# A change to a kernel

A Trainium2 kernel in raw Bass. Each change is traced through the code before it is run; then its result is given, and at the end why.

## The inputs

From the reference program:

~~~python
D_MODEL = 1024
BATCH = 1
SEQ = 256
DEPTH = 2
DEC_BATCH = 1
DEC_SEQ = 256
PAST_LEN = 128
GRID_W = 64
Q_BLOCK = 128
ROPE_THETA = 10000.0
EPS = 1e-6
N_HEADS_A = 8
N_KV_HEADS_A = 2
HEAD_DIM_A = 64
N_HEADS_B = 8
QK_NOPE_DIM = 64
QK_ROPE_DIM = 32
V_DIM_B = 64
Q_LORA = 256
KV_LORA = 128
WIDTH_A = N_HEADS_A * HEAD_DIM_A
WIDTH_B = N_HEADS_B * V_DIM_B
D_MIX = WIDTH_A + WIDTH_B
KV_WIDTH_A = N_KV_HEADS_A * HEAD_DIM_A
D_IN = WIDTH_A + 2 * KV_WIDTH_A + Q_LORA + KV_LORA + QK_ROPE_DIM
D_FF = 2816
CONV_W = 3
N_MOD = 6
kernel_name = "hybrid_gqa_mla_convffn_encoder"
_drawn_inputs = setup_inputs
def setup_inputs(seed: int = 0) -> dict:
    key = jax.random.key(seed)
    ks = jax.random.split(key, 24)
    f32 = jnp.float32
    def nrm(k, shape, scale):
        return jax.random.normal(k, shape, f32) * scale
    def gain(k, shape):
        return 1.0 + 0.02 * jax.random.normal(k, shape, f32)
    return {
        "x_prompt": nrm(ks[0], (BATCH, SEQ, D_MODEL), 1.0),
        "x_sample": nrm(ks[1], (DEC_BATCH, DEC_SEQ, D_MODEL), 1.0),
        "c_prompt": nrm(ks[2], (BATCH, D_MODEL), 1.0),
        "c_sample": nrm(ks[3], (DEC_BATCH, D_MODEL), 1.0),
        "w_ada": nrm(ks[4], (DEPTH, D_MODEL, N_MOD * D_MODEL), 0.02),
        "b_ada": nrm(ks[5], (DEPTH, N_MOD * D_MODEL), 0.01),
        "g_attn": gain(ks[6], (DEPTH, D_MODEL)),
        "w_in": nrm(ks[7], (DEPTH, D_MODEL, D_IN), D_MODEL ** -0.5),
        "g_q_a": gain(ks[8], (DEPTH, HEAD_DIM_A)),
        "g_k_a": gain(ks[9], (DEPTH, HEAD_DIM_A)),
        "g_cq": gain(ks[10], (DEPTH, Q_LORA)),
        "w_uq": nrm(ks[11], (DEPTH, Q_LORA, N_HEADS_B * (QK_NOPE_DIM + QK_ROPE_DIM)), Q_LORA ** -0.5),
        "g_ckv": gain(ks[12], (DEPTH, KV_LORA)),
        "w_ukv": nrm(ks[13], (DEPTH, KV_LORA, N_HEADS_B * (QK_NOPE_DIM + V_DIM_B)), KV_LORA ** -0.5),
        "g_out_a": gain(ks[14], (DEPTH, WIDTH_A)),
        "g_out_b": gain(ks[15], (DEPTH, WIDTH_B)),
        "w_o": nrm(ks[16], (DEPTH, D_MIX, D_MODEL), D_MIX ** -0.5),
        "g_ffn": gain(ks[17], (DEPTH, D_MODEL)),
        "w_up": nrm(ks[18], (DEPTH, D_MODEL, 2 * D_FF), D_MODEL ** -0.5),
        "conv_w": nrm(ks[19], (DEPTH, CONV_W, 2 * D_FF), CONV_W ** -0.5),
        "conv_b": nrm(ks[20], (DEPTH, 2 * D_FF), 0.01),
        "w_down": nrm(ks[21], (DEPTH, D_FF, D_MODEL), D_FF ** -0.5),
        "g_final": gain(ks[22], (D_MODEL,)),
    }
def setup_inputs(seed=0):
    import zlib
    import numpy as np
    out = dict(_drawn_inputs(seed))
    spreads = {}
    factors = {'g_attn': 8.0,
     'g_q_a': 8.0,
     'g_k_a': 8.0,
     'g_cq': 8.0,
     'g_ckv': 6.842,
     'g_out_a': 7.082,
     'g_out_b': 7.209,
     'g_ffn': 5.532,
     'conv_b': 8.0,
     'g_final': 2.821}
    for name, (base, spread) in spreads.items():
        noise = np.random.default_rng([zlib.crc32(name.encode()), seed]).standard_normal(out[name].shape)
        drawn = base * np.exp(spread * noise) if base else spread * noise
        out[name] = __import__('jax').numpy.asarray(drawn.astype(out[name].dtype))
    for name, factor in factors.items():
        out[name] = (out[name] * factor).astype(out[name].dtype)
    return out
~~~

## The kernel

This version passes the check below. Parts that the changes do not touch are left out, as marked.

~~~python
from contextlib import ExitStack
import concourse.bass as bass
import numpy as np
from concourse import mybir
F32 = mybir.dt.float32
F32R = mybir.dt.float32r
ALU = mybir.AluOpType
ACT = mybir.ActivationFunctionType
AX_X = mybir.AxisListType.X
P = 128
D_MODEL = 1024
DEPTH = 2
SEQ = 256
NSEQ = 2
T = NSEQ * SEQ
TT = T // P
KD = D_MODEL // P
GRID_W = 64
THETA = 10000.0
EPS = 1e-6
HEADS = 8
HD = 64
KV_HEADS = 2
NOPE = 64
ROT = 32
QK_B = NOPE + ROT
Q_LORA = 256
KV_LORA = 128
D_FF = 2816
FT = D_FF // P
N_MOD = 6
C_CQ = 0
C_CKV = C_CQ + Q_LORA
C_KR = C_CKV + KV_LORA
C_Q = C_KR + ROT
C_K = C_Q + HEADS * HD
C_V = C_K + KV_HEADS * HD
D_IN = C_V + KV_HEADS * HD
CHUNKS = [(C_CQ, 256), (C_CKV, 160), (C_Q, 256), (C_Q + 256, 256), (C_K, 256)]
SLOT = 1024
RING = 4
GROUPS = [8, 8, 6]
S_IN = 0
S_UQ = S_IN + 2 * len(CHUNKS)
S_UKV = S_UQ + 4
S_WO = S_UKV + 2
S_FFN = S_WO + KD
S_UP, S_DOWN = [], []
_at = S_FFN
for _n in GROUPS:
    S_UP.append(_at)
    S_DOWN.append(_at + 2 * _n)
    _at += 2 * _n + KD
SLOTS = _at
ROUNDS = SLOTS // RING
assert SLOTS % RING == 0 and sum(GROUPS) == FT
PC_GATTN = 0
PC_GFFN = PC_GATTN + KD
PC_GOUT = PC_GFFN + KD
PC_GCQ = PC_GOUT + KD
PC_GCKV = PC_GCQ + 2
PC_BADA = PC_GCKV + 1
PC_CW = PC_BADA + N_MOD * KD
PC_CB = PC_CW + 3 * 2 * FT
NPC = PC_CB + 2 * FT
SHIFT_A, SCALE_A, GATE_A, SHIFT_F, SCALE_F, GATE_F = range(N_MOD)
UNITS = [("a", s, p + 4 * g, g == 0) for s in range(NSEQ) for p in range(4) for g in range(2)]
UNITS += [("b", s, h, True) for s in range(NSEQ) for h in range(HEADS)]
NU = len(UNITS)
QK_BLOCKS = [(0, 0, 4), (0, 4, 4), (1, 8, 2)]
ORDER = [(0, SCALE_A), (0, GATE_A), (0, SHIFT_F), (0, SCALE_F), (0, GATE_F),
         (1, SHIFT_A), (1, SCALE_A), (1, GATE_A), (1, SHIFT_F), (1, SCALE_F), (1, GATE_F)]
ADA_NUMBER = {v: n for n, v in enumerate(ORDER)}
ADA_RING = 4
def ada_plan():
    plan = [(("in", 0), 4, 2), (("in", 1), 8, 1), (("in", 2), 9, 1)]
    plan += [(("unit", i), S_WO - 1, 1) for i in range(1, 27, 3)]
    plan += [(("wo", m), S_WO + m, n) for m, n in enumerate([2, 1, 2, 1, 2, 1, 1, 1])]
    ups = [[1] * 8, [2, 1, 2, 1, 2, 1, 2, 1], [2, 2, 2, 2, 2, 1]]
    downs = [[0, 1, 1, 1, 1, 1, 1, 0], [0, 1, 1, 1, 1, 1, 1, 0], [0, 1, 1, 0, 1, 1, 1, 0]]
    for g in range(len(GROUPS)):
        plan += [(("up", g, i), S_UP[g] + 2 * i, n) for i, n in enumerate(ups[g])]
        plan += [(("down", g, m), S_DOWN[g] + m, n) for m, n in enumerate(downs[g])]
    plan = [((0,) + key, at, n) for key, at, n in plan]
    plan += [((1, "up", 0, i), SLOTS + S_UP[0] + 2 * i, 1) for i in range(GROUPS[0])]
    return plan
ADA_PLAN = ada_plan()
ADA_TAKES = {key: n for key, _, n in ADA_PLAN}
ADA_SLOT_AT = [0] * KD + [at for _, at, n in ADA_PLAN for _ in range(n)]
N_ADA = KD * len(ORDER)
assert len(ADA_SLOT_AT) == N_ADA, len(ADA_SLOT_AT)
AHEAD = 2 * RING
ADA_BEHIND = [ADA_SLOT_AT[k - ADA_RING] + (AHEAD if k >= KD + ADA_RING else RING - 1) for k in range(KD, N_ADA)]
LAST_BEFORE_WO = S_WO + 2 * RING - 2
ADA_BEHIND = [LAST_BEFORE_WO if a < S_WO + AHEAD and ADA_SLOT_AT[k + KD - ADA_RING] == S_WO - 1 else a
              for k, a in enumerate(ADA_BEHIND)]
ADA_BEHIND = [max(ADA_BEHIND[:k + 1]) for k in range(len(ADA_BEHIND))]
assert ADA_BEHIND[-1] < DEPTH * SLOTS
LAG_P, LAG_O = 2, 3
NORM_WARM = 14
WARM_UP = {-1: 14, 0: 12, 1: 8, 2: 6}
STATS_AT_UNIT = {12: (0, 0), 20: (0, 1), 28: (1, 0)}
NORM_A_AT = 24
def plan_banks(L, count):
    use = {}
    def take(key, bank):
        use[key] = (bank, count[bank])
        count[bank] += 1
    take("norm1", 6)
    take("rstd1", 6)
    for c in range(len(CHUNKS)):
        for t in range(TT):
            take(("proj", c, t), t)
    for j in range(3):
        take(("lat", j), 4 + j)
    for s in range(4):
        for t in range(TT):
            take(("uq", s, t), t)
    for s in range(2):
        for t in range(TT):
            take(("ukv", s, t), t)
    take("kat", 7)
    pairs = 0
    for i in range(-1, NU + LAG_O):
        if i + 1 < NU and UNITS[i + 1][3]:
            take(("qt", i + 1), 4 + pairs % 2)
            pairs += 1
        if 0 <= i < NU:
            take(("s", i), i % 3)
        if 0 <= i - LAG_P < NU:
            take(("pt", i - LAG_P), 3)
        if 0 <= i - LAG_O < NU:
            take(("o", i - LAG_O), 6 + (i - LAG_O) % 2)
    for k in range(KD):
        take(("ot", k), k % 4)
    for m in range(KD):
        take(("wo", m), 4 + m % 2)
    take("norm2", 6)
    take("rstd2", 6)
    for g, n in enumerate(GROUPS):
        for i in range(n):
            take(("up", g, i, 0), 2 * (i % 2))
# ... lines 143 to 146 left out
USES = [1, 1, 0, 0, 0, 0, 0, 1]
USE = [plan_banks(L, USES) for L in range(DEPTH)]
def encoder_kernel(nc, x_t, c_t, c_rows, w_slots, shift_slots, ada_slots, params, g_qk, g_fin, tables, ident_d, y_t):
    ctx = ExitStack()
    with ctx:
        base = [16512]
        def sem(name):
            return ctx.enter_context(nc.semaphore(name))
        def put(name, shape, dt=F32, at=None):
            size = 4 * int(np.prod(shape[1:]))
            if at is None:
                at = base[0]
                base[0] += (size + 31) // 32 * 32
            return nc.alloc_sbuf_tensor_at(name, shape, dt, offset=at)
# ... lines 161 to 166 left out
        a_lo = put("a_lo", [P, 8, T], F32R)
        w_raw = put("w_raw", [P, RING, SLOT])
        w_hi = put("w_hi", [P, RING, SLOT], F32R)
        w_lo = put("w_lo", [P, RING, SLOT], F32R)
        ada_raw = put("ada_raw", [P, 4, SLOT])
        c_all = put("c_all", [P, NSEQ, SLOT])
        ada_prod = put("ada_prod", [P, SLOT])
# ... lines 174 to 201 left out
        assert base[0] <= nc.sbuf_usable_end, base[0]
        qb = put("qb", [P, TT, HEADS, QK_B], at=at_h)
        shift0 = put("shift0", [P, KD, SLOT], at=at_h)
        kb = put("kb", [P, TT, HEADS, QK_B], at=at_h + 12288)
        vb = put("vb", [P, TT, HEADS * HD], at=at_h + 24576)
        ct_hi = put("ct_hi", [P, 3, T], F32R, at=at_act)
        ct_lo = put("ct_lo", [P, 3, T], F32R, at=at_act + 6144)
        prob = put("prob", [P, 3, 2, SEQ], at=at_act + 2048)
        prob_t = put("prob_t", [P, 2, 2, SEQ], at=at_act + 16384)
        qk_t = put("qk_t", [P, 2, T], at=at_act + 20480)
        ka_t = put("ka_t", [P, T], at=at_act + 24576)
        qa_t = put("qa_t", [P, 2, 2, SEQ], at=at_act + 12288)
        qb_tmp = put("qb_tmp", [P, TT, HEADS, ROT], at=at_act + 26624)
        junk_o = put("junk_o", [P, 512], at=at_act)
        shift_row = put("shift_row", [NSEQ, SLOT], at=at_o)
        xn = put("xn", [P, 2, T], at=at_o)
        hf = put("hf", [P, 2, T], at=at_o + 4096)
        sq_x = put("sq_x", [P, 2, T], at=at_o + 10240)
        sq_qk = put("sq_qk", [P, TT, 4 * HD], at=at_o)
        rope_tmp = put("rope_tmp", [P, TT, 4 * HD], at=at_o + 4096)
        junk = put("junk", [P, 512], at=at_o + 14336)
        u_sb = put("u_sb", [P, 2, 2, T], at=at_proj)
        sil = put("sil", [P, 2, T], at=at_proj + 8192)
        af = put("af", [P, 2, T], at=at_proj + 12288)
        ps = ctx.enter_context(nc.psum_tensor("ps", [P, 8, 512], F32))
        def qk_stat(r, h0, nh):
            return st_qk[:, r, :].rearrange("p (t h) -> p t h", t=TT)[:, :, h0:h0 + nh]
        cos_a = tab[:, 0, 0:2 * HD].rearrange("p (e d) -> p e d", e=2)
        sin_a = tab[:, 1, 0:2 * HD].rearrange("p (e d) -> p e d", e=2)
        cos_b = tab[:, 0, 2 * HD:].rearrange("p (e d) -> p e d", e=2)
        sin_b = tab[:, 1, 2 * HD:].rearrange("p (e d) -> p e d", e=2)
        c_landed = sem("c_landed")
        shift0_landed = [sem(f"shift0_landed{k}") for k in range(2)]
        row_ready = sem("row_ready")
        loaded = sem("loaded")
        raw_landed = [sem(f"raw_landed{j}") for j in range(RING)]
        raw_free = sem("raw_free")
        hi_done = sem("hi_done")
        split_done = sem("split_done")
        slot_free = sem("slot_free")
        ada_landed = [sem(f"ada_landed{j}") for j in range(4)]
        ada_used = sem("ada_used")
        mod_ready = sem("mod_ready")
        c_ready = sem("c_ready")
        c_rows_ready = sem("c_rows_ready")
        full = [sem(f"bank_full{b}") for b in range(8)]
        free = [sem(f"bank_free{b}") for b in range(8)]
        const_ready = sem("const_ready")
        ssum_ready = sem("ssum_ready")
        rstd_ready = sem("rstd_ready")
        root_ready = sem("root_ready")
        xn_ready = sem("xn_ready")
        h_hi_ready = sem("h_hi_ready")
        h_ready = sem("h_ready")
        sq_q = sem("sq_q")
        lat_sq = sem("lat_sq")
        lat_ready = sem("lat_ready")
        ct_hi_ready = sem("ct_hi_ready")
        ct_ready = sem("ct_ready")
        qk_sq = sem("qk_sq")
        qk_ms = sem("qk_ms")
        qk_root = sem("qk_root")
        qk_ready = sem("qk_ready")
        kr_ready = sem("kr_ready")
        ka_ready = sem("ka_ready")
        b_ready = sem("b_ready")
        qt_ready = sem("qt_ready")
        max_ready = sem("max_ready")
        exp_ready = sem("exp_ready")
        pt_ready = sem("pt_ready")
        o_root = sem("o_root")
        o_ready = sem("o_ready")
        ot_hi_ready = sem("ot_hi_ready")
        ot_ready = sem("ot_ready")
        x_upd = sem("x_upd")
        sq_ready = sem("sq_ready")
        mid_tap = sem("mid_tap")
        taps_done = sem("taps_done")
        sil_ready = sem("sil_ready")
        af_ready = sem("af_ready")
        a_hi_ready = sem("a_hi_ready")
        a_ready = sem("a_ready")
        y_done = sem("y_done")
        stored = sem("stored")
        def bank(key):
            return USE[0][key][0]
        def n_use(L, key):
            return USE[L][key][1]
        def wait_full(eng, L, key, plus=0):
            eng.wait_ge(full[bank(key)], n_use(L, key) + 1 + plus)
        def wait_free(eng, L, key, plus=0):
            n = n_use(L, key) + plus
            if type(n) is not int or n > 0:
                eng.wait_ge(free[bank(key)], n)
        def rot_view(ap, f):
            return ap.rearrange("p t (s f d) -> p t s f d", s=2, f=2)[:, :, :, f, :]
        block = ctx.enter_context(nc.Block())
        N_LOADS = 7
        @block.sync
        def _(sp):
            def load_ada(n_vec, kt):
                sp.wait_ge(ada_used, 8 * n_vec + kt + 1)
                sp.dma_start(ada_raw[:, kt % 4, :], ada_slots[8 * n_vec + kt]).then_inc(ada_landed[kt % 4], 16)
            def load_slot(n):
                j = n % RING
                sp.wait_ge(raw_free, n + 1)
                sp.dma_start(w_raw[:, j, :], w_slots[n]).then_inc(raw_landed[j], 16)
            sp.dma_start(cact[:], c_t).then_inc(c_landed, 16)
            sp.dma_start(c_all[:], c_rows).then_inc(c_landed, 16)
            for half in range(2):
                for kt in range(2):
                    load_ada(0, 4 * half + kt)
                sp.dma_start(shift0[:, 4 * half:4 * half + 4, :],
                             shift_slots[4 * half:4 * half + 4].rearrange("k p n -> p k n")
                             ).then_inc(shift0_landed[half], 16)
                for kt in range(2, 4):
                    load_ada(0, 4 * half + kt)
                sp.dma_start(x[:, 4 * half:4 * half + 4, :], x_t[:, 4 * half:4 * half + 4, :]).then_inc(loaded, 16)
            sp.dma_start(par[:], params).then_inc(loaded, 16)
            sp.dma_start(gqk[:], g_qk).then_inc(loaded, 16)
            sp.dma_start(gfin[:], g_fin).then_inc(loaded, 16)
            sp.dma_start(tab[:], tables).then_inc(loaded, 16)
            sp.dma_start(ident[:], ident_d).then_inc(loaded, 16)
            for n in range(DEPTH * SLOTS):
                load_slot(n)
                for k in range(KD, N_ADA):
                    if ADA_BEHIND[k - KD] == n:
                        load_ada(k // KD, k % KD)
            for k in range(KD):
                sp.wait_ge(y_done, k + 1)
                sp.dma_start(y_t[:, k, :], x[:, k, :]).then_inc(stored, 16)
            sp.wait_ge(stored, 16 * KD)
        @block.gpsimd
        def _(pool):
            nc.gpsimd.memset(ones[:], 1.0)
            nc.gpsimd.memset(eps[:], EPS)
            nc.gpsimd.drain()
            pool.sem_inc(const_ready, 1)
            pool.sem_inc(raw_free, RING)
            pool.wait_ge(c_ready, 1)
            def lo_slot(j, n):
                pool.wait_ge(hi_done, n + 1)
                nc.gpsimd.tensor_tensor(w_lo[:, j, :], w_raw[:, j, :], w_hi[:, j, :].bitcast(F32), ALU.subtract)
                nc.gpsimd.drain()
                pool.sem_inc(raw_free, 1)
                pool.sem_inc(split_done, 1)
            def lo_rounds(L, r0, r1):
                with pool.Fori(0, r1 - r0) as r:
                    for j in range(RING):
                        lo_slot(j, RING * r + (L * SLOTS + RING * r0 + j))
            for L in range(DEPTH):
                lo_rounds(L, 0, S_WO // RING)
                for s in range(S_WO, S_WO + 3):
                    lo_slot(s % RING, L * SLOTS + s)
                pool.wait_ge(kr_ready, L + 1)
                wait_b = ("uq", 3, TT - 1)
                pool.wait_ge(free[bank(wait_b)], n_use(L, wait_b) + 1)
                for t in range(TT):
                    for f in range(2):
                        nc.gpsimd.tensor_tensor(rot_view(qb_tmp[:, t], f), rot_view(qb[:, t, :, NOPE:], 1 - f),
                                                rot_view(sin_b[:, t % 2:t % 2 + 1, :], f).broadcast_to(
                                                    [P, HEADS, 2, ROT // 4]), ALU.mult)
                nc.gpsimd.drain()
                for t in range(TT):
                    nc.gpsimd.tensor_tensor(qb[:, t, :, NOPE:], qb[:, t, :, NOPE:],
                                            cos_b[:, t % 2:t % 2 + 1, :].broadcast_to([P, HEADS, ROT]), ALU.mult)
                    nc.gpsimd.tensor_copy(kb[:, t, :, NOPE:], kr_rot[:, t:t + 1, :].broadcast_to([P, HEADS, ROT]))
                nc.gpsimd.drain()
                nc.gpsimd.tensor_tensor(qb[:, :, :, NOPE:], qb[:, :, :, NOPE:], qb_tmp[:], ALU.add)
                nc.gpsimd.drain()
                pool.sem_inc(b_ready, 1)
                lo_slot((S_WO + 3) % RING, L * SLOTS + S_WO + 3)
                lo_rounds(L, S_WO // RING + 1, ROUNDS)
        @block.tensor
        def _(pe):
            mm = nc.tensor.matmul
            pe.sem_inc(slot_free, RING - 1)
            def slot(L, s):
                pe.wait_ge(split_done, L * SLOTS + s + 1)
                return s % RING
            def product(out, stat, mov, first, last, release=0):
                hh = mm(out, stat[0], mov[0], start=first, stop=False)
                hl = mm(out, stat[0], mov[1], start=False, stop=False)
                if release >= 1:
                    hh.then_inc(slot_free, 1)
                if release >= 2:
                    hl.then_inc(slot_free, 1)
                return mm(out, stat[1], mov[0], start=False, stop=last)
            def keep_warm(b, count):
                for _ in range(count):
                    mm(ps[:, b, 0:P], ones[:], ones[:], start=True, stop=True)
            def norm_sums(L, half):
                n = 2 * L + half
                last_norm = L == DEPTH
                next_key = None if last_norm else [("proj", 0, 0), ("up", 0, 0, 0)][half]
                used = USES[6] if last_norm else n_use(L, f"norm{half + 1}")
                pe.wait_ge(ssum_ready, n + 1)
                if used > 0:
                    pe.wait_ge(free[6], used)
                for t in range(TT):
                    last = mm(ps[:, 6, t:t + 1], ssum[:, t * P:t * P + P], ones[:, 0:1], start=True, stop=True)
                last.then_inc(full[6], 1)
                pe.wait_ge(free[6], used + 1)
                pe.wait_ge(rstd_ready, n + 1)
                for t in range(TT):
                    last = mm(ps[:, 6, t * P:t * P + P], rstd[:, t:t + 1].broadcast_to([P, P]), ident[:], start=True, stop=True)
                last.then_inc(full[6], 1)
                if next_key:
                    wait_free(pe, L, next_key)
                    keep_warm(bank(next_key), NORM_WARM)
            def output_transposes(L, k):
                pe.wait_ge(o_ready, 2 * L + k // 4 + 1)
                wait_free(pe, L, ("ot", k))
                for t in range(TT):
                    last = nc.tensor.transpose(ps[:, k % 4, t * P:t * P + P], o_sb[:, t, k * P:k * P + P], ident[:])
                last.then_inc(full[k % 4], 1)
            def out_tile(L, m, ks, release):
                j = slot(L, S_WO + m)
                if 0 in ks:
                    wait_free(pe, L, ("wo", m))
                for k in ks:
                    pe.wait_ge(ot_ready, KD * L + k + 1)
                    last = product(ps[:, 4 + m % 2, :], [r[:, j, k * P:k * P + P] for r in (w_hi, w_lo)],
                                   [r[:, k, :] for r in (h_hi, h_lo)], k == 0, k == KD - 1, release * int(k == ks[0]))
                if KD - 1 in ks:
                    last.then_inc(full[4 + m % 2], 1)
# ... lines 428 to 456 left out
            for L in range(DEPTH):
                norm_sums(L, 0)
                for c, (col, width) in enumerate(CHUNKS):
                    if c == len(CHUNKS) - 1:
                        pe.wait_ge(lat_ready, L + 1)
# ... lines 462 to 467 left out
                    def part(k, t, first, last, release=0):
                        j = halves[k // 4]
                        w = [r[:, j, (k % 4) * width:(k % 4 + 1) * width] for r in (w_hi, w_lo)]
                        st = [r[:, k, t * P:t * P + P] for r in (h_hi, h_lo)]
                        return product(ps[:, t, 0:width], st, w, first, last, release)
                    if c == 0:
                        for k in range(KD):
# ... lines 475 to 477 left out
                            for t in range(TT):
                                if k == 0:
                                    wait_free(pe, L, ("proj", c, t))
                                last = part(k, t, k == 0, k == KD - 1, int(k == 0 and t == 0))
                                if k == KD - 1:
                                    last.then_inc(full[t], 1)
                    else:
                        for t in range(TT):
                            wait_free(pe, L, ("proj", c, t))
                            for k in range(KD):
                                if t == 0 and k % 4 == 0:
                                    halves[k // 4] = slot(L, S_IN + 2 * c + k // 4)
                                last = part(k, t, k == 0, k == KD - 1, 2 * int(k == 0 and t == 0))
                            last.then_inc(full[t], 1)
                width = 2 * QK_B
                for s in range(4):
# ... lines 494 to 496 left out
                    for t in range(TT):
                        wait_free(pe, L, ("uq", s, t))
                        for k in range(2):
                            last = product(ps[:, t, 0:width], [r[:, k, t * P:t * P + P] for r in (ct_hi, ct_lo)],
                                           [r[:, j, k * width:(k + 1) * width] for r in (w_hi, w_lo)], k == 0, k == 1,
                                           (1 + int(s == 0)) * int(k == 0 and t == 0))
                        last.then_inc(full[t], 1)
                pe.wait_ge(ct_ready, 3 * L + 3)
# ... lines 505 to 515 left out
                for i in range(-1, NU + LAG_O):
                    if i + 1 < NU and UNITS[i + 1][3]:
                        group, s, h, _ = UNITS[i + 1]
                        b = bank(("qt", i + 1))
                        wait_free(pe, L, ("qt", i + 1))
                        if group == "b" and UNITS[i][0] == "a":
                            pe.wait_ge(b_ready, L + 1)
                        for q in range(2):
                            if group == "a":
                                last = nc.tensor.transpose(ps[:, b, q * P:q * P + P],
                                                           proj[:, 2 * s + q, C_Q + h * P:C_Q + h * P + P], ident[:])
                            else:
                                nc.tensor.transpose(ps[0:QK_B, b, q * P:q * P + P], qb[:, 2 * s + q, h, :], ident[:])
                                last = nc.tensor.transpose(ps[0:QK_B, b, SEQ + q * P:SEQ + q * P + P],
# ... lines 530 to 534 left out
                    if 0 <= i < NU:
# ... lines 536 to 541 left out
                        for q in range(2):
                            if group == "a":
                                st, mv = qa_t[:, buf, h // 4, q * P:q * P + P], ka_t[:, s * SEQ:(s + 1) * SEQ]
                            else:
                                st, mv = qk_t[0:QK_B, buf, q * P:q * P + P], qk_t[0:QK_B, buf, SEQ:2 * SEQ]
                            last = mm(ps[:, i % 3, q * SEQ:(q + 1) * SEQ], st, mv, start=True, stop=True)
# ... lines 548 to 558 left out
                    if 0 <= i - LAG_O < NU:
# ... lines 560 to 564 left out
                        for q in range(2):
                            for k in range(2):
                                if group == "a":
                                    v = proj[:, 2 * s + k, C_V + HD * (h // 4):C_V + HD * (h // 4) + HD]
                                else:
                                    v = vb[:, 2 * s + k, h * HD:(h + 1) * HD]
                                last = mm(ps[:, b, q * HD:(q + 1) * HD], prob_t[:, u % 2, k, q * P:q * P + P], v,
# ... lines 572 to 585 left out
                norm_sums(L, 1)
                for g, n in enumerate(GROUPS):
                    peeled = 0
                    if g == 0:
                        peeled = 1
                        for k in range(KD):
                            pe.wait_ge(h_ready, 16 * L + 8 + k + 1)
                            for j in range(2):
# ... lines 594 to 597 left out
                                last = product(ps[:, bank(key), :], [r[:, j, k * P:k * P + P] for r in (w_hi, w_lo)],
                                               [r[:, k, :] for r in (h_hi, h_lo)], k == 0, k == KD - 1,
                                               int((k == 0 and j == 0) or (k == KD - 1 and j > 0)))
                                if k == KD - 1:
                                    last.then_inc(full[bank(key)], 1)
                        for j in range(2, RING):
                            key = ("up", 0, 1, j - 2)
                            slot(L, S_UP[0] + j)
# ... lines 606 to 609 left out
                            last.then_inc(full[bank(key)], 1)
                    with pe.Fori(peeled, n // 2) as it:
                        for e in range(2):
                            for half in range(2):
                                key = ("up", g, e, half)
                                pe.wait_ge(split_done, 4 * it + (L * SLOTS + S_UP[g] + 2 * e + half + 1))
                                wait_free(pe, L, key, it)
                                j = (S_UP[g] + 2 * e + half) % RING
                                for k in range(KD):
                                    last = product(ps[:, bank(key), :],
# ... lines 620 to 630 left out
        def _(act):
            A = nc.scalar.activation
            prepared = [0]
            def prepare(func):
                n = prepared[0]
                prepared[0] += 1
                A(unread[:, n:n + 1], eps[:], func)
            def root_of_norm(n_full, n):
                act.wait_ge(full[6], n_full)
                A(root[:], ps[:, 6, 0:TT], ACT.Sqrt, bias=eps[:], scale=1.0 / D_MODEL)
                nc.scalar.drain()
                act.sem_inc(free[6], 1)
                act.sem_inc(root_ready, 1)
            def make_h(L, half):
                sh, sc = (SHIFT_A, SCALE_A) if half == 0 else (SHIFT_F, SCALE_F)
                act.wait_ge(mod_ready, max(ADA_NUMBER[(L, sc)], ADA_NUMBER.get((L, sh), 0)) + 2)
                for k in range(KD):
# ... lines 648 to 657 left out
            def square_x(k, n):
                A(sq_x[:, n % 2, :], x[:, k, :], ACT.Square).then_inc(sq_ready, 1)
            def hi_slot(j, n, landed):
                act.wait_ge(slot_free, n + 1)
                act.wait_ge(raw_landed[j], landed)
                nc.scalar.copy(w_hi[:, j, :], w_raw[:, j, :]).then_inc(hi_done, 1)
            def split_hi(L, s):
                n = L * SLOTS + s
                if n < DEPTH * SLOTS:
                    hi_slot(n % RING, n, 16 * (n // RING + 1))
            def stats(g, s):
                for t in (2 * s, 2 * s + 1):
                    A(junk_o[:], o_sb[:, t, 512 * g:512 * g + 512], ACT.Square, scale=512 ** -0.5,
                      accum_out=st_o[:, 0, 2 * t + g:2 * t + g + 1])
                    nc.scalar.drain()
            def group_root(g):
                A(st_o[:, 1, g::2], st_o[:, 0, g::2], ACT.Sqrt, bias=eps[:]).then_inc(o_root, 1)
            def output_hi(L, k):
                wait_full(act, L, ("ot", k))
                A(h_hi[:, k, :], ps[:, k % 4, :], ACT.Identity,
                  scale=par[:, L, PC_GOUT + k:PC_GOUT + k + 1]).then_inc(ot_hi_ready, 1)
# ... lines 679 to 696 left out
            for L in range(DEPTH):
                root_of_norm(n_use(L, "norm1") + 1, 2 * L)
                make_h(L, 0)
                split_hi(L, 3)
                for c, (col, width) in enumerate(CHUNKS):
                    for t in range(TT):
                        wait_full(act, L, ("proj", c, t))
# ... lines 704 to 739 left out
                for s in range(2):
                    for t in range(TT):
                        wait_full(act, L, ("ukv", s, t))
                        if s == 0:
                            nc.scalar.copy(kb[:, t, :, 0:NOPE],
                                           ps[:, t, :].rearrange("p (h d) -> p h d", h=HEADS)).then_inc(free[t], 1)
                        else:
                            nc.scalar.copy(vb[:, t, :], ps[:, t, :]).then_inc(free[t], 1)
                    if s == 0:
# ... lines 749 to 755 left out
                for i in range(-1, NU):
                    if i + 1 < NU and UNITS[i + 1][3]:
                        u = i + 1
                        b, buf = bank(("qt", u)), QT_BUF(u)
                        wait_full(act, L, ("qt", u))
                        last_reader = QT_LAST_READER(u)
                        if last_reader is not None:
                            wait_full(act, L, ("s", last_reader))
                        if UNITS[u][0] == "a":
                            for g in range(KV_HEADS):
                                nc.scalar.copy(qa_t[64 * g:64 * g + 64, buf, g, :], ps[64 * g:64 * g + 64, b, 0:SEQ])
                        else:
                            nc.scalar.copy(qk_t[0:QK_B, buf, :], ps[0:QK_B, b, :])
                        nc.scalar.drain()
                        act.sem_inc(free[b], 1)
                        act.sem_inc(qt_ready, 1)
                    if i >= 0:
                        d = HD if UNITS[i][0] == "a" else QK_B
                        act.wait_ge(max_ready, L * NU + i + 1)
                        if i >= 3:
# ... lines 776 to 795 left out
                for k in range(LAG_O, KD):
                    output_hi(L, k)
                split_hi(L, S_WO + 3)
                for m in range(KD):
                    n = KD + 2 * KD * L + m
# ... lines 801 to 803 left out
                    if m < KD - 1:
                        split_hi(L, S_WO + 4 + m)
                root_of_norm(n_use(L, "norm2") + 1, 2 * L + 1)
                prepare(ACT.Silu)
                make_h(L, 1)
                split_hi(L, S_WO + 4 + KD - 1)
                for g, n in enumerate(GROUPS):
                    first = sum(GROUPS[:g])
                    with act.Fori(0, n // 2) as it:
                        for e in range(2):
                            tile = L * FT + first + e
                            for half in range(2):
                                ft = 2 * it + (half * FT + first + e)
                                key = ("up", g, e, half)
                                act.wait_ge(full[bank(key)], it + (n_use(L, key) + 1))
                                A(u_sb[:, e, half, :], ps[:, bank(key), :], ACT.Identity,
                                  bias=par[:, L, bass.ds(ft + PC_CB, 1)],
                                  scale=par[:, L, bass.ds(ft + (PC_CW + 2 * FT), 1)]).then_inc(mid_tap, 1)
                            act.wait_ge(taps_done, 2 * it + (tile + 1))
                            A(sil[:, e, :], u_sb[:, e, 1, :], ACT.Silu).then_inc(sil_ready, 1)
                            act.wait_ge(af_ready, 2 * it + (tile + 1))
                            nc.scalar.copy(a_hi[:, bass.ds(2 * it + e, 1), :], af[:, e:e + 1, :]).then_inc(a_hi_ready, 1)
                            for half in range(2):
                                n0 = L * SLOTS + S_UP[g] + 4 + 2 * e + half
                                hi_slot(n0 % RING, RING * it + n0, 16 * it + 16 * (n0 // RING + 1))
                    if g < len(GROUPS) - 1:
                        with act.Fori(0, KD // 4) as it:
                            for e in range(4):
                                n0 = L * SLOTS + S_DOWN[g] + 4 + e
                                hi_slot(n0 % RING, RING * it + n0, 16 * it + 16 * (n0 // RING + 1))
                    else:
                        for m in range(KD):
                            if m < KD - 1:
                                split_hi(L, S_DOWN[g] + 4 + m)
                            if m == KD - 1:
                                prepare(ACT.Sqrt)
                            n = KD + 2 * KD * L + KD + m
                            act.wait_ge(x_upd, 2 * KD * L + KD + m + 1)
                            act.wait_ge(sq_q, n - 1)
                            square_x(m, n)
            root_of_norm(USES[6] + 1, 2 * DEPTH)
        @block.vector
        def _(dve):
            V = nc.vector
            taken = [KD]
            def ada_at(L, key):
                for _ in range(ADA_TAKES.get((L,) + key, 0)):
                    ada_slot(taken[0] // KD, taken[0] % KD)
                    taken[0] += 1
            def ada_slot(n, j):
                dve.wait_ge(ada_landed[j % 4], 16 * (2 * n + j // 4 + 1))
                L, v = ORDER[n]
                for s in range(NSEQ):
                    V.scalar_tensor_tensor(out=ada_prod[:], in0=ada_raw[:, j % 4, :], scalar=1.0, in1=c_all[:, s, :],
                                           op0=ALU.mult, op1=ALU.mult, accum_out=mod[:, L, v, j, s:s + 1])
                    V.drain()
                dve.sem_inc(ada_used, 1)
                if j == KD - 1:
                    if n == 0:
                        dve.wait_ge(loaded, 16 * N_LOADS)
                    finish(L, v, mod[:, L, v, :, :])
            def finish(L, v, total):
                m = mod[:, L, v, :, :]
                bias = par[:, L, PC_BADA + v * KD:PC_BADA + (v + 1) * KD]
                V.tensor_tensor(m, total, bias.rearrange("p (k o) -> p k o", o=1).broadcast_to([P, KD, NSEQ]), ALU.add)
                V.drain()
                if v in (SCALE_A, SCALE_F):
                    g0 = PC_GATTN if v == SCALE_A else PC_GFFN
                    V.tensor_scalar(m, m, 1.0, None, ALU.add)
                    V.drain()
                    V.tensor_tensor(m, m, par[:, L, g0:g0 + KD].rearrange("p (k o) -> p k o", o=1).broadcast_to(
                        [P, KD, NSEQ]), ALU.mult)
                    V.drain()
                dve.sem_inc(mod_ready, 1)
            def root_inverse(n):
                dve.wait_ge(root_ready, n + 1)
                V.reciprocal(rstd[:], root[:])
                V.drain()
                dve.sem_inc(rstd_ready, 1)
            def normalise(L, half):
                if half == 0:
                    for g in range(KV_HEADS):
                        V.memset(qa_t[64 - 64 * g:128 - 64 * g, :, g, :], 0.0)
                root_inverse(2 * L + half)
                wait_full(dve, L, f"rstd{half + 1}")
                def lo(k):
                    n = 16 * L + 8 * half + k
                    dve.wait_ge(h_hi_ready, n + 1)
                    V.tensor_tensor(h_lo[:, k, :], hf[:, k % 2, :], h_hi[:, k, :].bitcast(F32),
                                    ALU.subtract).then_inc(h_ready, 1)
                for k in range(KD):
                    V.tensor_tensor(xn[:, k % 2, :], x[:, k, :], ps[:, 6, :], ALU.mult).then_inc(xn_ready, 1)
# ... lines 896 to 901 left out
            def normalise_group(L, g):
                dve.wait_ge(o_root, 2 * L + g + 1)
                V.reciprocal(st_o[:, 0, g::2], st_o[:, 1, g::2])
                V.drain()
                for t in range(TT):
                    o = o_sb[:, t, 512 * g:512 * g + 512]
                    V.tensor_scalar(o, o, st_o[:, 0, 2 * t + g:2 * t + g + 1], None, ALU.mult)
                V.drain()
                dve.sem_inc(o_ready, 1)
            def output_lo(L, k):
                dve.wait_ge(ot_hi_ready, KD * L + k + 1)
                V.scalar_tensor_tensor(out=h_lo[:, k, :], in0=ps[:, k % 4, :],
                                       scalar=par[:, L, PC_GOUT + k:PC_GOUT + k + 1],
                                       in1=h_hi[:, k, :].bitcast(F32), op0=ALU.mult, op1=ALU.subtract)
                V.drain()
                dve.sem_inc(free[k % 4], 1)
                dve.sem_inc(ot_ready, 1)
            def add_square(n):
                dve.wait_ge(sq_ready, n + 1)
                V.tensor_tensor(ssum[:], ssum[:], sq_x[:, n % 2, :], ALU.add)
                V.drain()
                dve.sem_inc(sq_q, 1)
            def update_x(L, key, k, v, plus=0, done=True):
                wait_full(dve, L, key, plus)
                for s in range(NSEQ):
                    c = slice(s * SEQ, (s + 1) * SEQ)
                    if type(k) is int:
                        xs, gate = x[:, k, c], mod[:, L, v, k, s:s + 1]
                    else:
                        xs, gate = x[:, bass.ds(k, 1), c], mod[:, L, v, bass.ds(k, 1), s]
                    V.scalar_tensor_tensor(out=xs, in0=ps[:, bank(key), c], scalar=gate, in1=xs,
# ... lines 933 to 935 left out
                if done:
                    dve.sem_inc(x_upd, 1)
            dve.sem_inc(ada_used, 4)
            dve.wait_ge(c_rows_ready, 1)
            V.memset(ssum[:], 0.0)
# ... lines 941 to 949 left out
            for L in range(DEPTH):
# ... lines 951 to 955 left out
                        def quarter(ap, f):
                            return ap.rearrange("p e (s f d) -> p e s f d", s=2, f=2)[:, :, :, f, :]
# ... lines 958 to 978 left out
                V.tensor_tensor(kr_rot[:], kr_rot[:], kr_tmp[:], ALU.add).then_inc(kr_ready, 1)
                for n, (w, h0, nh) in enumerate(QK_BLOCKS, len(QK_BLOCKS) * L):
                    dve.wait_ge(qk_sq, n + 1)
                    V.tensor_reduce(out=qk_stat(0, h0, nh),
# ... lines 983 to 989 left out
                            def view(ap, f):
                                return ap.rearrange("p (h s f d) -> p h s f d", s=2, f=2, d=HD // 4)[:, :, :, f, :]
# ... lines 992 to 1020 left out
                for i in range(NU + LAG_O):
                    if i < NU:
                        d = HD if UNITS[i][0] == "a" else QK_B
                        wait_full(dve, L, ("s", i))
                        V.tensor_reduce(out=mx[:, i, :], in_=ps[:, i % 3, :].rearrange("p (q k) -> p q k", q=2),
# ... lines 1026 to 1038 left out
                    if 0 <= i - LAG_O < NU:
# ... lines 1040 to 1042 left out
                        wait_full(dve, L, ("o", u))
                        col = h * HD + (512 if group == "b" else 0)
                        V.tensor_tensor(o_sb[:, 2 * s:2 * s + 2, col:col + HD],
                                        ps[:, b, 0:2 * HD].rearrange("p (q d) -> p q d", q=2),
# ... lines 1047 to 1068 left out
                normalise(L, 1)
                for g, n in enumerate(GROUPS):
                    first = sum(GROUPS[:g])
                    def tile(i, quad):
# ... lines 1073 to 1103 left out
                    for m in range(KD):
                        update_x(L, ("down", g, m), m, GATE_F, done=g == len(GROUPS) - 1)
                        if g == len(GROUPS) - 1 and m >= 1:
                            add_square(n_sq + m - 1)
                        ada_at(L, ("down", g, m))
                add_square(n_sq + KD - 1)
                dve.sem_inc(ssum_ready, 1)
            assert taken[0] == N_ADA, taken
            root_inverse(2 * DEPTH)
            dve.wait_ge(full[6], USES[6] + 2)
# ... lines 1114 to 1116 left out
_BLOCKS = [u for u in range(NU) if UNITS[u][3]]
def _block_of(u):
    return max(n for n, first in enumerate(_BLOCKS) if first <= u)
def QT_BUF(u):
    return _block_of(u) % 2
def QT_DONE(L, u):
    return L * len(_BLOCKS) + _block_of(u) + 1
def QT_LAST_READER(u):
    n = _block_of(u)
    return _BLOCKS[n - 1] - 1 if n >= 2 else None
def _tables():
    out = []
# ... lines 1129 to 1139 left out
def _columns(v, n):
    return np.moveaxis(v.reshape(*v.shape[:-1], n, P), -1, 0)
def _pack(inp):
# ... lines 1143 to 1150 left out
    ada = ada[[L for L, _ in ORDER], [v for _, v in ORDER]].reshape(-1, P, SLOT)
    slots = np.zeros((DEPTH, SLOTS, P, SLOT), np.float32)
    w_in = f["w_in"]
    wa, kva = HEADS * HD, KV_HEADS * HD
# ... lines 1155 to 1161 left out
    w_in = w_in[:, :, order]
    for c, (col, width) in enumerate(CHUNKS):
        v = w_in[:, :, col:col + width].reshape(DEPTH, 2, 4, P, width).transpose(0, 1, 3, 2, 4)
        slots[:, S_IN + 2 * c:S_IN + 2 * c + 2, :, 0:4 * width] = v.reshape(DEPTH, 2, P, 4 * width)
# ... lines 1166 to 1170 left out
    def by_column_tile(w, k):
        n = w.shape[2] // P
        return w.reshape(DEPTH, k, P, n, P).transpose(0, 3, 2, 1, 4).reshape(DEPTH, n, P, k * P)
    slots[:, S_WO:S_WO + KD] = by_column_tile(f["w_o"], KD)
    up = by_column_tile(f["w_up"], KD)
    first = 0
    for g, n in enumerate(GROUPS):
        s = S_UP[g]
        slots[:, s:s + 2 * n:2] = up[:, first:first + n]
# ... lines 1180 to 1188 left out
    ins = {
        "x_t": x_t, "c_t": c_t, "c_rows": c_rows, "w_slots": slots.reshape(DEPTH * SLOTS, P, SLOT),
        "shift_slots": shift, "ada_slots": ada,
        "params": np.concatenate(par, -1), "g_qk": np.broadcast_to(gqk, (P, *gqk.shape)),
        "g_fin": _columns(f["g_final"], KD), "tables": _tables(), "ident": np.eye(P, dtype=np.float32),
    }
    return {k: np.ascontiguousarray(v) for k, v in ins.items()}
def kernel(**inputs):
    import concourse.bacc as bacc
    from concourse.bass_utils import run_bass_kernel_spmd
    arrays = _pack(inputs)
    nc = bacc.Bacc("TRN2", target_bir_lowering=False, num_devices=1)
    args = [nc.dram_tensor(k, v.shape, F32, kind="ExternalInput").ap() for k, v in arrays.items()]
    y = nc.dram_tensor("y_t", (P, KD, T), F32, kind="ExternalOutput").ap()
    encoder_kernel(nc, *args, y)
    r = run_bass_kernel_spmd(nc, [arrays], core_ids=[0])
    y = np.asarray(r.results[0]["y_t"]).transpose(2, 1, 0).reshape(NSEQ, SEQ, D_MODEL)
    return y[0:1], y[1:2]
~~~

## The check

Each version is built for the chip and then run in the instruction-level simulator with its race detector on. The run must end, and the outputs must be finite and agree with the reference within bounds. A version can fail by a data race, a semaphore race, a deadlock, NaN or inf, wrong values, a read of memory that it has not written, or a refusal by the build. The simulator fills memory that was never written with NaN and refuses most reads of bytes that still belong to an earlier tile.

## Change 1, to the kernel above

~~~diff
--- before.py
+++ after.py
@@ -89,11 +89,8 @@
 ADA_SLOT_AT = [0] * KD + [at for _, at, n in ADA_PLAN for _ in range(n)]
 N_ADA = KD * len(ORDER)
 assert len(ADA_SLOT_AT) == N_ADA, len(ADA_SLOT_AT)
-AHEAD = 2 * RING
-ADA_BEHIND = [ADA_SLOT_AT[k - ADA_RING] + (AHEAD if k >= KD + ADA_RING else RING - 1) for k in range(KD, N_ADA)]
-LAST_BEFORE_WO = S_WO + 2 * RING - 2
-ADA_BEHIND = [LAST_BEFORE_WO if a < S_WO + AHEAD and ADA_SLOT_AT[k + KD - ADA_RING] == S_WO - 1 else a
-              for k, a in enumerate(ADA_BEHIND)]
+ADA_BEHIND = [ADA_SLOT_AT[k - ADA_RING] + 3 for k in range(KD, N_ADA)]
+ADA_ATTENTION = range(KD + 2 * ADA_RING, KD + 13)
 ADA_BEHIND = [max(ADA_BEHIND[:k + 1]) for k in range(len(ADA_BEHIND))]
 assert ADA_BEHIND[-1] < DEPTH * SLOTS
 LAG_P, LAG_O = 2, 3
@@ -240,6 +237,7 @@
         split_done = sem("split_done")
         slot_free = sem("slot_free")
         ada_landed = [sem(f"ada_landed{j}") for j in range(4)]
+        ada_later_landed = [sem(f"ada_later_landed{j}") for j in range(4)]
         ada_used = sem("ada_used")
         mod_ready = sem("mod_ready")
         c_ready = sem("c_ready")
@@ -324,9 +322,6 @@
             sp.dma_start(ident[:], ident_d).then_inc(loaded, 16)
             for n in range(DEPTH * SLOTS):
                 load_slot(n)
-                for k in range(KD, N_ADA):
-                    if ADA_BEHIND[k - KD] == n:
-                        load_ada(k // KD, k % KD)
             for k in range(KD):
                 sp.wait_ge(y_done, k + 1)
                 sp.dma_start(y_t[:, k, :], x[:, k, :]).then_inc(stored, 16)
@@ -339,16 +334,21 @@
             pool.sem_inc(const_ready, 1)
             pool.sem_inc(raw_free, RING)
             pool.wait_ge(c_ready, 1)
+            def load_ada(n_vec, kt):
+                pool.wait_ge(ada_used, 8 * n_vec + kt + 1)
+                pool.dma_start(ada_raw[:, kt % 4, :], ada_slots[8 * n_vec + kt]).then_inc(ada_later_landed[kt % 4], 16)
             def lo_slot(j, n):
                 pool.wait_ge(hi_done, n + 1)
                 nc.gpsimd.tensor_tensor(w_lo[:, j, :], w_raw[:, j, :], w_hi[:, j, :].bitcast(F32), ALU.subtract)
                 nc.gpsimd.drain()
                 pool.sem_inc(raw_free, 1)
                 pool.sem_inc(split_done, 1)
+                for k in range(KD, N_ADA):
+                    if ADA_BEHIND[k - KD] == n and k not in ADA_ATTENTION:
+                        load_ada(k // KD, k % KD)
             def lo_rounds(L, r0, r1):
-                with pool.Fori(0, r1 - r0) as r:
-                    for j in range(RING):
-                        lo_slot(j, RING * r + (L * SLOTS + RING * r0 + j))
+                for n in range(L * SLOTS + RING * r0, L * SLOTS + RING * r1):
+                    lo_slot(n % RING, n)
             for L in range(DEPTH):
                 lo_rounds(L, 0, S_WO // RING)
                 for s in range(S_WO, S_WO + 3):
@@ -370,6 +370,9 @@
                 nc.gpsimd.tensor_tensor(qb[:, :, :, NOPE:], qb[:, :, :, NOPE:], qb_tmp[:], ALU.add)
                 nc.gpsimd.drain()
                 pool.sem_inc(b_ready, 1)
+                if L == 0:
+                    for k in ADA_ATTENTION:
+                        load_ada(k // KD, k % KD)
                 lo_slot((S_WO + 3) % RING, L * SLOTS + S_WO + 3)
                 lo_rounds(L, S_WO // RING + 1, ROUNDS)
         @block.tensor
@@ -851,7 +854,10 @@
                     ada_slot(taken[0] // KD, taken[0] % KD)
                     taken[0] += 1
             def ada_slot(n, j):
-                dve.wait_ge(ada_landed[j % 4], 16 * (2 * n + j // 4 + 1))
+                if n == 0:
+                    dve.wait_ge(ada_landed[j % 4], 16 * (j // 4 + 1))
+                else:
+                    dve.wait_ge(ada_later_landed[j % 4], 16 * (2 * (n - 1) + j // 4 + 1))
                 L, v = ORDER[n]
                 for s in range(NSEQ):
                     V.scalar_tensor_tensor(out=ada_prod[:], in0=ada_raw[:, j % 4, :], scalar=1.0, in1=c_all[:, s, :],
~~~

### Trace

1. The hunks, in order.
- Plan constants: `ADA_BEHIND` becomes `ADA_SLOT_AT[k - ADA_RING] + 3`; `AHEAD` and `LAST_BEFORE_WO` go; `ADA_ATTENTION = range(KD + 2 * ADA_RING, KD + 13)` is new.
- Semaphores: four `ada_later_landed` are added.
- Sync block: the loads of `ada_raw` for k >= 8 leave the slot loop.
- Pool: a `load_ada` on its own queue; `lo_slot` issues the loads planned behind n, except those in `ADA_ATTENTION`; `lo_rounds` is unrolled in Python.
- Pool after `b_ready`: the `ADA_ATTENTION` loads, for L == 0.
- Vector: `ada_slot` waits on `ada_landed` for n == 0, else on `ada_later_landed`.

2. Slot numbers. `S_UQ` = 10, `S_UKV` = 14, `S_WO` = 16, `S_FFN` = 24. Group 0 has up 24 and down 40; group 1 has 48 and 64; group 2 has 72 and 84. SLOTS = 92, ROUNDS = 23. The plan takes 4 + 9 + 11 + 8 + 6 + 12 + 6 + 11 + 5 + 8 = 80 slots, and with KD that is 88 = `N_ADA`, so the assert holds.

3. `ADA_SLOT_AT` by k: 0..7 give 0; 8 and 9 give 4; 10 gives 8; 11 gives 9; 12..20 give 15 (nine units, `range(1, 27, 3)`); 21..31 give 16,16,17,18,18,19,20,20,21,22,23; 32 gives 24; 33 gives 26. The last eight, 80..87, give 116..130.

4. The new `ADA_BEHIND` for load k is the value at k-4, plus 3. Loads 8..11 are behind 3; 12 and 13 behind 7; 14 behind 11; 15 behind 12; 16..24 behind 18; 25 and 26 behind 19; 27 behind 20; 87 behind 122 + 3 = 125. The running maximum changes none of these, and 125 < 184 passes the remaining assert.

5. `ADA_ATTENTION` is range(16, 21), that is loads 16..20. Nine loads, 16..24, are behind 18. Loads 21..24 are therefore not excluded by `k not in ADA_ATTENTION` and belong to `lo_slot` with n = 18.

6. Are the new operands and waits legal? The Pool DMA goes DRAM to SBUF, fp32 to fp32, [128, 1024], which the software DGE accepts. The semaphore increment is 16. Four more semaphores join the printed list. No SBUF tensor is added.

7. Are the semaphore counts right? Load k uses `ada_later_landed[k % 4]`. Load 8 is the first on index 0 and `ada_slot(1, 0)` waits 16*(0+0+1) = 16. Load 12 makes 32, with a wait of 16*(0+1+1) = 32. Load 16 makes 48, and `ada_slot(2, 0)` waits 16*(2+0+1) = 48. Load 84 is the twentieth and the wait is 16*(18+1+1) = 320. Two loads in flight on one semaphore would be dangerous, as the Trainium skill's DMA page says, but load k waits `ada_used` >= k+1, which with the initial 4 means slot k-4 was consumed, so each semaphore has one load in flight. This also orders the overwrite of `ada_raw[:, k % 4, :]`: `ada_used` is incremented after `V.drain()`. No semaphore race appears, and the Sync loads 0..7 keep their separate semaphores.

8. First trips on Pool. After n = 3 it waits `ada_used` >= 9..12 for loads 8..11, so slots 4..7 must be used. Those landed from Sync. Their consumption lies in omitted lines; `taken = [KD]` shows that the first eight are taken outside `ada_at`. `raw_free` and `split_done` for n = 3 are incremented before this wait, so weights 0..3 remain available. Load 12 behind n = 7 needs slot 8 used, which the ("in", 0) takes supply. Load 14 (n = 11) needs slot 10, and load 15 (n = 12) needs slot 11, taken at ("in", 1) and ("in", 2). The exact places of these calls are left out. Chunks 1 and 2 need weight slots 2..5, split before Pool blocks at 11 or 12. No cycle shows here.

9. Middle trip, n = 18. `lo_rounds(0, 0, 4)` covers n = 0..15, then `for s in range(S_WO, S_WO + 3)` runs 16, 17, 18. In `lo_slot(2, 18)` Pool reaches the loop over k and meets k = 21 first. `load_ada(2, 5)` executes `pool.wait_ge(ada_used, 22)`. Has Pool already issued loads 16..20 at this point? Their only call is `for k in ADA_ATTENTION`, placed after `pool.sem_inc(b_ready, 1)`, later in the same Pool program. Sync issues only `load_ada(0, ...)`, so no other queue supplies them.

10. What reaches `ada_used` = 22? The initial 4 plus 18 consumed slots, 0..17. `ada_slot(2, 0)`, which is slot 16, waits `ada_later_landed[0]` >= 48. Only loads 8 and 12 are out on index 0, giving 32. Slots 0..15 consumed give 4 + 16 = 20, which is below 22. Vector takes slots in strict order through `taken`, so nothing can skip slot 16.

11. The cycle is closed: Pool at load 21 needs slot 17 consumed; Vector needs load 16 landed; load 16 stands behind Pool's wait in program order. On Vector, takes at units 1, 4, 7 and 10 use slots 12..15, and unit 13 asks for slot 16 and stops. The exact line of that `ada_at` call is left out, but wherever it stands the count cannot reach 22. `b_ready` also stays at 0, so TensorE would stop at the first "b" unit regardless.

12. Could the wait be met by something else? The printed increments of `ada_used` are `dve.sem_inc(ada_used, 4)` and one per `ada_slot`; the omitted Vector lines presumably hold the calls for slots 0..7. Raising it elsewhere would break the ring for the loads already checked.

13. Remaining places. Unrolled `lo_rounds` gives the same n and j order as the loop: first n = 0, then n = 20 for `S_WO // RING + 1` = 5, last n = 183. `lo_slot` for 19 comes after the attention loads. Loads 25 onward are never reached. No data race precedes the stop, since every load waits on its consumer.

14. Weighing: the Pool–Vector cycle at n = 18 occurs on every schedule, because it rests only on program order and counts of 20 against 22. The landing waits and buffer reuse close properly before it. The forecast is a hang in layer 0, with Pool stuck on `ada_used` >= 22 and Vector on `ada_later_landed[0]` >= 48.

Verdict before the run: it deadlocks (chance of passing: 3 in 100).

### Result

The version deadlocked.

~~~text
DeadlockException: Deadlock detected!
simulate(): machine quiescent with 14 timeline(s) still parked — deadlock:
  Core 0: PL waits for DVE, DVE waits for PL.
  The program has branches, so an instruction said to be still to come may never run.
  Core 0: PL is stuck at I-644 (DMACopy, kernel.py:339): ada_used (Sem121) is 20 and must be >= 22. DVE I-10299 (Drain, just before kernel.py:1031) would add 1, but comes 3 instructions after I-10296, where DVE is stuck; 71 more instructions would add to it.
  Core 0: DVE is stuck at I-10296 (TensorScalarPtr, kernel.py:863): ada_later_landed0 (Sem117) is 32 and must be >= 48. PL I-650 (DMACopy, kernel.py:339) would add 16, but comes 3 instructions after I-644, where PL is stuck; 17 more instructions would add to it.
  Core 0: PE is stuck at I-2683 (Matmult, kernel.py:531): b_ready (Sem159) is 0 and must be >= 1. PL I-672 (Drain, just before kernel.py:339) would add 1, but comes 24 instructions after I-644, where PL is stuck; 1 more instruction would add to it.
  Core 0: ACT is stuck at I-7769 
~~~

## Trying a fix

Steps 5 and 9 to 11 found it: PL I-644 is load 21, wanting `ada_used` 22 against 20; DVE I-10296 wants load 16, 48 against 32. `ADA_ATTENTION` stops four loads short. The repair extends it to load 24, keeping order and releasing `b_ready` first. The message's ACT line is cut.

~~~diff
--- before.py
+++ after.py
@@ -91,5 +91,5 @@
 assert len(ADA_SLOT_AT) == N_ADA, len(ADA_SLOT_AT)
 ADA_BEHIND = [ADA_SLOT_AT[k - ADA_RING] + 3 for k in range(KD, N_ADA)]
-ADA_ATTENTION = range(KD + 2 * ADA_RING, KD + 13)
+ADA_ATTENTION = range(KD + 2 * ADA_RING, KD + 17)
 ADA_BEHIND = [max(ADA_BEHIND[:k + 1]) for k in range(len(ADA_BEHIND))]
 assert ADA_BEHIND[-1] < DEPTH * SLOTS
~~~

Loads 16 to 24 now follow `b_ready` in order. Load 24 needs slot 20, taken at unit 25, while `split_hi(L, S_WO + 3)` comes after ScalarE's unit loop, so slot 19 is not wanted earlier. Later loads wait behind weight s + 3 for a take at s, whose tile needs at most s + 1. The risk is a left-out take placed later than likely, or a fault in the layers not yet reached; both look small. Chance of passing: 87 in 100.

The patched version passed the check.

The run confirms that loads 16 to 24, issued after `b_ready`, end the hang and that layer 1 finishes too; the patched version was not run on a chip. The patch cures the fault and gives up no part of the change. Pool may now wait until the take at unit 25 before it splits weight slot 19. The forecast guessed at where the left-out takes stand. No printed line shows another place to mend.

## Why change 1 failed

A wait must not stand ahead of the load it depends on in the same queue. The rule comes from the code's program order and counts. Before the change Sync issued all loads in ascending k with none set aside, so none was overtaken. A chip would hang too, which is not run: the Trainium skill's DMA page puts the wait on the issuing sequencer before dispatch.

The trace in hindsight. The trace's forecast was right. Step 9 decided it, by finding that loads 16..20 are issued only after load 21's wait; step 10 supplied the counts. Step 11 leaned on the left-out place of the unit takes, and step 12 guessed at the omitted calls for slots 0..7; the printed `ada_used` of 20 agrees with both. Step 8 left the early takes open, and the stop at I-644 shows that Pool got past them. One detail the trace lacks: the I-650 that the message names, three instructions after I-644, is likely load 24, also on index 0. It sits behind the same wait and asks for 25 itself. The patched version keeps it behind load 16.

To carry over. When loads of one ring share an in-order queue and some are deferred, list the loads in the order in which the queue issues them. Check that no load's wait stands ahead of an earlier load that the wait depends on.
